# A change to a kernel

A Trainium2 kernel in raw Bass. Each change is traced through the code before it is run; then its result is given, and at the end why.

## The inputs

From the reference program:

~~~python
D_MODEL = 2048
BATCH = 1
SEQ = 256
DEPTH = 1
D_MIX = D_MODEL
HEAD_DIM = 128
ATTN_WIDTH = D_MIX // 2
N_ATTN_HEADS = ATTN_WIDTH // HEAD_DIM
ROPE_DIM = HEAD_DIM // 4
ROPE_THETA = 500000.0
DILATED_PATTERNS = ((128, 1), (512, 4), (2048, 16))
ATTN_BLOCK = 128
RNN_WIDTH = D_MIX - ATTN_WIDTH
RNN_BLOCKS = 16
RNN_BLOCK_DIM = RNN_WIDTH // RNN_BLOCKS
CONV_WIDTH = 4
RGLRU_C = 8.0
PEER_HEADS = 8
PEER_NKEYS = 128
PEER_EXPERTS = PEER_NKEYS * PEER_NKEYS
PEER_TOPK = 16
PEER_KEY_DIM = 128
PEER_TOKEN_BLOCK = 128
PLE_DIM = 256
PROJ_IN = 3 * ATTN_WIDTH + 2 * RNN_WIDTH
EPS = 1e-6
kernel_name = "hybrid_dilated_attn_rglru_peer_block"
_drawn_inputs = setup_inputs
def setup_inputs(seed: int = 0) -> dict:
    key = jax.random.key(seed)
    ks = jax.random.split(key, 26)
    def nrm(k, shape, scale):
        return jax.random.normal(k, shape, jnp.float32) * scale
    def gain(k, shape):
        return 1.0 + 0.05 * jax.random.normal(k, shape, jnp.float32)
    a0 = jax.random.uniform(ks[11], (DEPTH, RNN_WIDTH), jnp.float32, 0.9, 0.999) ** (1.0 / RGLRU_C)
    return {
        "x": nrm(ks[0], (BATCH, SEQ, D_MODEL), 1.0),
        "p": nrm(ks[1], (DEPTH, BATCH, SEQ, PLE_DIM), 1.0),
        "positions": jnp.broadcast_to(jnp.arange(SEQ, dtype=jnp.int32), (BATCH, SEQ)),
        "mix_norm": gain(ks[2], (DEPTH, D_MODEL)),
        "w_in": nrm(ks[3], (DEPTH, D_MODEL, PROJ_IN), D_MODEL ** -0.5),
        "conv_w": nrm(ks[4], (DEPTH, CONV_WIDTH, RNN_WIDTH), CONV_WIDTH ** -0.5),
        "conv_b": nrm(ks[5], (DEPTH, RNN_WIDTH), 0.02),
        "rg_wa": nrm(ks[6], (DEPTH, RNN_BLOCKS, RNN_BLOCK_DIM, RNN_BLOCK_DIM), RNN_BLOCK_DIM ** -0.5),
        "rg_ba": nrm(ks[7], (DEPTH, RNN_WIDTH), 0.02),
        "rg_wx": nrm(ks[8], (DEPTH, RNN_BLOCKS, RNN_BLOCK_DIM, RNN_BLOCK_DIM), RNN_BLOCK_DIM ** -0.5),
        "rg_bx": nrm(ks[9], (DEPTH, RNN_WIDTH), 0.02),
        "rg_lambda": jnp.log(a0) - jnp.log1p(-a0),
        "attn_out_norm": gain(ks[12], (DEPTH, ATTN_WIDTH)),
        "rnn_out_norm": gain(ks[13], (DEPTH, RNN_WIDTH)),
        "w_out": nrm(ks[14], (DEPTH, D_MIX, D_MODEL), D_MIX ** -0.5),
        "ffn_norm": gain(ks[15], (DEPTH, D_MODEL)),
        "peer_wq": nrm(ks[16], (DEPTH, D_MODEL, PEER_HEADS * 2 * PEER_KEY_DIM), D_MODEL ** -0.5),
        "peer_subkeys": nrm(ks[17], (DEPTH, PEER_HEADS, 2, PEER_NKEYS, PEER_KEY_DIM), PEER_KEY_DIM ** -0.5),
        "peer_u": nrm(ks[18], (DEPTH, PEER_EXPERTS, D_MODEL), D_MODEL ** -0.5),
        "peer_v": nrm(ks[19], (DEPTH, PEER_EXPERTS, D_MODEL), 0.5),
        "ple_norm": gain(ks[20], (DEPTH, D_MODEL)),
        "ple_w_gate": nrm(ks[21], (DEPTH, D_MODEL, D_MODEL), D_MODEL ** -0.5),
        "ple_b_gate": nrm(ks[22], (DEPTH, D_MODEL), 0.02),
        "ple_proj": nrm(ks[23], (DEPTH, PLE_DIM, D_MODEL), PLE_DIM ** -0.5),
        "final_norm": gain(ks[24], (D_MODEL,)),
    }
def setup_inputs(seed=0):
    import zlib
    import numpy as np
    out = dict(_drawn_inputs(seed))
    spreads = {}
    factors = {'rg_ba': 6.969, 'rg_bx': 5.321, 'ple_norm': 8.0, 'ple_b_gate': 49.452}
    for name, (base, spread) in spreads.items():
        noise = np.random.default_rng([zlib.crc32(name.encode()), seed]).standard_normal(out[name].shape)
        drawn = base * np.exp(spread * noise) if base else spread * noise
        out[name] = __import__('jax').numpy.asarray(drawn.astype(out[name].dtype))
    for name, factor in factors.items():
        out[name] = (out[name] * factor).astype(out[name].dtype)
    return out
~~~

## The kernel

This version passes the check below. Parts that the changes do not touch are left out, as marked.

~~~python
from contextlib import ExitStack
import numpy as np
import concourse.bass as bass
from concourse import mybir
ALU = mybir.AluOpType
ACT = mybir.ActivationFunctionType
AX_X = mybir.AxisListType.X
F32 = mybir.dt.float32
BF16 = mybir.dt.bfloat16
F32R = mybir.dt.float32r
I32 = mybir.dt.int32
U32 = mybir.dt.uint32
P = 128
S = 256
TB = S // P
D = 2048
KC = D // P
HEADS = 8
A = HEADS * P
RC = 8
ROT = 16
SCALE = float(P) ** -0.5
EPS = 1e-6
TAPS = 4
RGLRU_C = 8.0
PH = 8
HC = 2 * PH
KEYS = 128
TOPK = 16
SLOTS = PH * TOPK
NEG = -3.0e38
MASKED = -1.0e30
UW = 1024
RAW = 8
CV = 4
GE = 8
NG = 128 // GE
AHEAD = 5
U_XR = 0
U_GATE = U_XR + 16
U_QKV = U_GATE + 16
U_OUTR = U_QKV + 48
U_OUTA = U_OUTR + 16
U_WQ = U_OUTA + 16
U_U0 = U_WQ + 32
U_VU = U_U0 + 16 * AHEAD
U_V1 = U_VU + 32 * (NG - AHEAD)
U_PROJ = U_V1 + 16 * AHEAD
U_PLE = U_PROJ + 4
UNITS = U_PLE + 32
M_OUTR, M_OUTA, M_V = 6, 10, 14
M_PROJ = M_V + 4 * NG
M_PLE = M_PROJ + 4
C_MIX, C_FFN, C_PLE = 0, 16, 32
C_GA, C_GR, C_CW, C_CB, C_BA, C_BX, C_LAM = 48, 56, 64, 96, 104, 112, 120
C_FREQ = 128
C_END = 144
TAU = 6.283185307179586
TAU1 = 6.28125
TAU2 = 0.0019350051879882812
TAU3 = 3.019915981956753e-07
ROUND = 12582912.0
def build(nc, stream, x, x_t, positions, cols, masks, w_a, w_x, subkeys, p_t, b_gate, final_norm, iota, ident, g_dram, out):
    ctx = ExitStack()
    with ctx:
        def sb(name, shape, dt=F32):
            return ctx.enter_context(nc.sbuf_tensor(name, shape, dt))
        def sem(name):
            return ctx.enter_context(nc.semaphore(name))
        bank = [ctx.enter_context(nc.psum_tensor(f"bank{i}", [P, 512], F32)) for i in range(8)]
        xop = sb("xop", [P, KC, 2, S], F32R)
        with nc.sbuf_tensor("rtmp", [P, 2, D], F32) as rtmp:
            pass
        with nc.sbuf_tensor("rop", [P, GE, 2, S], F32R) as rop:
            pass
        with nc.sbuf_tensor("hot", [P, 2, 4, P, 8], BF16) as hot:
            pass
        wop = sb("wop", [P, GE, 2, S], F32R)
# ... lines 79 to 83 left out
        arena = sb("arena", [P, 14336])
# ... lines 85 to 87 left out
        ones = sb("ones", [P, P])
        sml = sb("sml", [P, 512])
# ... lines 90 to 95 left out
        bc = sb("bc", [P, S])
        grest = sb("grest", [P, S])
        sqt, sqsum = tmp[:, 0], tmp[:, 1, 0]
        qt, tkw = tmp[:, 0], tmp[:, 1]
        ar = arena
# ... lines 101 to 128 left out
        gt = ar[:, 10240:12288]
# ... lines 130 to 140 left out
        hi_done, lo_done, unit_used = sem("hi_done"), sem("lo_done"), sem("unit_used")
        col_in, const_in, x_in, bd_in, sk_in, late_in = sem("col_in"), sem("const_in"), sem("x_in"), sem("bd_in"), sem("sk_in"), sem("late_in")
# ... lines 143 to 145 left out
        mm_free, st_free, ua_free = sem("mm_free"), sem("st_free"), sem("ua_free")
        ssq_done = sem("ssq_done")
        xt_ready, xt_gain, xt_split = sem("xt_ready"), sem("xt_gain"), sem("xt_split")
# ... lines 149 to 155 left out
        pv_ready, pv_gain, at_split = sem("pv_ready"), sem("pv_gain"), sem("at_split")
# ... lines 157 to 163 left out
        hot_done, g_ready, g_copied = sem("hot_done"), sem("g_ready"), sem("g_copied")
        g_out = [sem("g_out0"), sem("g_out1")]
        g_in, g_used, wexp_done = sem("g_in"), sem("g_used"), sem("wexp_done")
# ... lines 167 to 170 left out
        N_CONST = 4
        block = ctx.enter_context(nc.Block())
        @block.sync
        def _(sp):
            for b in range(RAW):
                if b < 4:
                    sp.dma_start(xtr[:, 4 * b:4 * b + 4, :], x_t[:, 4 * b:4 * b + 4, :]).then_inc(xt_in[b], 16)
                sp.dma_start(raw[:, b, :], stream[b]).then_inc(raw_in[b], 16)
            with sp.Fori(1, UNITS // RAW) as i:
                for b in range(RAW):
                    sp.wait_ge(lo_done, RAW * i + b - RAW + 1)
                    sp.dma_start(raw[:, b, :], stream[RAW * i + b]).then_inc(raw_in[b], 16)
            for n in range(UNITS // RAW * RAW, UNITS):
                sp.wait_ge(lo_done, n - RAW + 1)
                sp.dma_start(raw[:, n % RAW, :], stream[n]).then_inc(raw_in[n % RAW], 16)
            for b in range(TB):
                for e in range(2):
                    sp.wait_ge(y_done, 2 * b + e + 1)
                    sp.dma_start(out[P * b:P * b + P, 1024 * e:1024 * e + 1024],
                                 xs[:, b, 1024 * e:1024 * e + 1024]).then_inc(out_done, 16)
            sp.wait_ge(out_done, 64)
        @block.gpsimd
        def _(pool):
            pool.memset(ones[:], 1.0).then_inc(one_done, 1)
            with pool.Fori(0, UNITS // CV // 2) as i:
                for b in range(2 * CV):
                    pool.wait_ge(hi_done, 2 * CV * i + b + 1)
                    pool.tensor_tensor(lo[:, b % CV, :], raw[:, b, :], hi[:, b % CV, :].bitcast(F32),
                                       ALU.subtract).then_inc(lo_done, 1)
            for n in range(UNITS // (2 * CV) * 2 * CV, UNITS):
                pool.wait_ge(hi_done, n + 1)
                pool.tensor_tensor(lo[:, n % CV, :], raw[:, n % RAW, :], hi[:, n % CV, :].bitcast(F32),
                                   ALU.subtract).then_inc(lo_done, 1)
        @block.scalar
        def _(act):
            made = [0]
            def round_unit(n, k, loop):
                act.wait_ge(raw_in[k], 2 * (n - k) + 16)
                if loop or n >= CV:
                    act.wait_ge(unit_used, n - CV + 1)
                act.activation(hi[:, k % CV, :], raw[:, k, :], ACT.Copy).then_inc(hi_done, 1)
            def round_to(n):
                while made[0] <= min(n, UNITS - 1):
                    round_unit(made[0], made[0] % RAW, False)
                    made[0] += 1
# ... lines 216 to 219 left out
            act.dma_start(iot[:], iota).then_inc(const_in, 16)
            def root(n, at_):
                act.wait_ge(mean_done, n + 1)
                act.activation(at_, at_, ACT.Sqrt).then_inc(root_done, 1)
            def squares(n, m, c):
                act.wait_ge(mm_free, m + 1)
                for b in range(TB):
                    ins = act.activation(junks[n - 1][:, c, b, :], hres[:, b, 512 * c:512 * c + 512], ACT.Square,
                                         accum_out=sml[:, 32 + 4 * b + c:33 + 4 * b + c])
                ins.then_inc(ssq_done, 1)
            def gains(n, c0, ks, src):
                for k in ks:
                    if k % 2 == 0 and n:
                        act.wait_ge(xt_ready, 8 * (n - 1) + k // 2 + 1)
                    if k % 2 == 0 and n != 1 and k >= 4:
                        act.wait_ge(xt_split, 8 * n + k // 2 - 1)
                    act.activation(xg[:, k, :] if n == 1 else tmp[:, k // 2 % 2, k % 2, :], src(k), ACT.Copy,
                                   scale=col[:, c0 + k:c0 + k + 1]).then_inc(xt_gain, 1)
            def turned(k):
                return bank[4 + k // 2 % 4][:, k % 2 * S:k % 2 * S + S]
            act.wait_ge(col_in, 16)
# ... lines 241 to 250 left out
                                  w.rearrange("(c e) i o -> e i c o", e=2)[e]).then_inc(bd_in, 16)
            act.wait_ge(x_in, 32)
            for b in range(TB):
                act.wait_ge(xt_gain, KC)
                act.activation(xs[:, b, :], hres[:, b, :], ACT.Square,
                               accum_out=sml[:, b:b + 1]).then_inc(ssq_done, 1)
            root(0, sml[:, 8:10])
            act.wait_ge(lam_done, 1)
            act.activation(sml[:, 272:280], sml[:, 264:272], ACT.Exp, scale=-1.0).then_inc(rate_exp, 1)
            round_to(U_GATE + 3 + CV - 1)
            for n in range(2 * RC):
                m, c = n // RC, n % RC
                act.wait_ge(bd_ready, n + 1)
# ... lines 264 to 270 left out
            act.activation(ar[:, 12288:14336], ar[:, 12288:14336], ACT.Gelu_apprx_tanh).then_inc(gelu_done, 1)
            def beside(m, u):
                if (m, u) == (0, 1):
                    root(1, naive)
                if (m, u) == (0, 4):
                    act.wait_ge(trig_ready, 1)
                    act.activation(sml[:, 128:192], sml[:, 64:128], ACT.Sin).then_inc(sin_done, 1)
                if (m, u) == (1, 0):
                    act.wait_ge(rm_done, 1)
                    act.dma_start(madd, masks[0]).then_inc(mask_in, 16)
                    act.dma_start(mcnt, masks[1]).then_inc(mask_in, 16)
                if m == 1 and u < 4:
                    for c in (2 * u, 2 * u + 1):
                        act.activation(ig[:, c, :], gate[:, c, :], ACT.Copy,
                                       scale=col[:, C_GR + c:C_GR + c + 1]).then_inc(rm_gain, 1)
                if m == 1 and 4 <= u < 6:
                    o = 1024 * (u - 4)
                    act.activation(rsq[:, o:o + 1024], ar[:, 12288 + o:13312 + o], ACT.Square).then_inc(rm_gain, 1)
                if (m, u) == (2, 4):
                    root(2, sml[:, 26:28])
            for m in range(6):
# ... lines 292 to 294 left out
                act.wait_ge(unit_used, U_QKV + 8 * m + 8)
                for b in range(TB):
                    dst = qk[:, b, 512 * m:512 * m + 512] if m < 4 else vsb[:, b, 512 * (m - 4):512 * (m - 3)]
                    ins = act.activation(dst, bank[m % 2 * 2 + b][:], ACT.Copy, scale=sml[:, 8 + b:9 + b])
                ins.then_inc(mm_free, 1)
            for i in range(HEADS + 3):
                if i < HEADS:
                    round_to(U_OUTR + 2 * i + CV - 1)
                h = i - 1
                if 0 <= h < HEADS:
                    act.wait_ge(nmx_done, h + 1)
                    act.activation(sm[:, h % 2, 0:P], sm[:, h % 2, 0:P], ACT.Exp, scale=SCALE,
                                   bias=sml[:, 16 + 2 * (h % 2):17 + 2 * (h % 2)])
                    act.activation(sm[:, h % 2, P:384], sm[:, h % 2, P:384], ACT.Exp, scale=SCALE,
# ... lines 309 to 316 left out
                if 0 <= h < HEADS:
                    act.wait_ge(pv_ready, h + 1)
                    if h >= 2:
                        act.wait_ge(at_split, h - 1)
                    act.activation(at[:, h % 2, :], bank[7][:, 0:S], ACT.Copy,
                                   scale=col[:, C_GA + h:C_GA + h + 1])
                    act.activation(sqt[:, h % 2, :], bank[7][:, 0:S], ACT.Square).then_inc(pv_gain, 1)
                if i < HEADS:
                    round_to(U_OUTR + 2 * i + 1 + CV - 1)
            root(3, sml[:, 24:26])
            for c in range(4):
                round_to(U_OUTA + 4 * c + 3 + CV - 1)
                squares(1, M_OUTA + c, c)
                if c == 0:
                    act.dma_start(ar[:, 4096:6144], subkeys).then_inc(sk_in, 16)
                if c >= 1:
                    gains(1, C_FFN, range(4 * c - 4, 4 * c), turned)
            gains(1, C_FFN, range(12, 16), turned)
            root(4, sml[:, 10:12])
            round_to(U_WQ + CV - 1)
            for kk in range(KC // 2):
                act.wait_ge(xg_scaled, kk + 1)
                act.activation(xop[:, 2 * kk:2 * kk + 2, 0, :], xg[:, 2 * kk:2 * kk + 2, :], ACT.Copy).then_inc(xg_high, 1)
            for j in range(HC):
                round_to(U_WQ + 2 * j + 1 + CV - 1)
                act.wait_ge(unit_used, U_WQ + 2 * j + 2)
                if j >= 2:
                    act.wait_ge(key_ready, j - 1)
                act.activation(qt[:, j % 2, :], bank[j % 4][:, 0:S], ACT.Copy).then_inc(st_free, 1)
            def gelu_tile(g, j, n0):
                act.wait_ge(unit_used, n0 + 2 * j + 2)
                start = g % AHEAD * (GE * S) + j * S
                act.activation(ar[:, bass.ds(start, S)] if not isinstance(start, int) else ar[:, start:start + S],
                               bank[4 + j % 2][:, 0:S], ACT.Gelu_apprx_tanh).then_inc(ua_free, 1)
            def ahead(g):
                n0 = U_U0 + 2 * GE * g
                for j in range(GE):
                    for e in range(2):
                        off = 2 * j + e + CV - 1
                        round_unit(n0 + off, off % RAW, True)
                    gelu_tile(g, j, n0)
            act.wait_ge(key_ready, HC)
            with act.Fori(0, 2) as g:
                ahead(g)
            act.wait_ge(bm_done, TB)
            act.activation(ex, ex, ACT.Exp).then_inc(eg_done, 1)
            def spread(g, j, first):
                n0, c = U_U0 + 2 * GE * g, GE * (g - 2) + j
                for e in range(2):
                    off = 2 * j + e + CV - 1
                    round_unit(n0 + off, off % RAW, True)
                gelu_tile(g, j, n0)
                b = j % 2
                for s in range(4):
                    act.wait_ge(g_ready, 4 * c + s + 1)
                    if s == 0 and not (first and j < 2):
                        act.wait_ge(g_out[b], 8 * (c - b))
                    act.activation(stg[b].rearrange("p (i t) -> p t i", t=16)[:, 4 * s:4 * s + 4, :],
                                   bank[s][:].rearrange("p (t i) -> p t i", t=4), ACT.Copy).then_inc(g_copied, 1)
                act.wait_ge(g_copied, 4 * c + 4)
                act.dma_start(g_dram[:, :, c * P:c * P + P].rearrange("g p x -> p g x") if isinstance(c, int)
                              else g_dram[:, :, bass.ds(c * P, P)].rearrange("g p x -> p g x"),
                              stg[b].rearrange("p (g x) -> p g x", g=NG)).then_inc(g_out[b], 16)
            for j in range(GE):
                spread(2, j, True)
            for j in range(GE):
                spread(3, j, False)
            act.wait_ge(g_out[0], 128)
            act.wait_ge(g_out[1], 128)
            act.dma_start(gt, g_dram[0]).then_inc(g_in, 16)
            ahead(AHEAD - 1)
            def v_units(n0):
                for off in range(CV - 1, 16 + CV - 1):
                    round_unit(n0 + off, off % RAW, True)
            def next_weights(g):
                act.wait_ge(g_used, g)
                act.dma_start(gt, g_dram[bass.ds(g, 1)].rearrange("g p x -> p (g x)")).then_inc(g_in, 16)
            with act.Fori(0, NG - AHEAD) as g:
                next_weights(g + 1)
# ... lines 396 to 399 left out
                        off = 16 + 2 * j + e + CV - 1
                        round_unit(n0 + off, off % RAW, True)
                    gelu_tile(g + AHEAD, j, n0 + 16)
            with act.Fori(NG - AHEAD, NG - 1) as g:
                next_weights(g + 1)
                v_units(U_V1 + 16 * (g - (NG - AHEAD)))
            for off in range(CV - 1, 16 + CV - 1):
                round_unit(U_V1 + 16 * (AHEAD - 1) + off, off % RAW, False)
            made[0] = U_PROJ + CV - 1
            act.wait_ge(wexp_done, 4 * NG)
            act.dma_start(fnb, final_norm).then_inc(late_in, 16)
            act.dma_start(bias, b_gate).then_inc(late_in, 16)
            for c in range(4):
                squares(2, M_PROJ - 4 + c, c)
                round_to(U_PROJ + c + 1)
            for m in range(4):
                act.wait_ge(unit_used, U_PROJ + m + 1)
                for b in range(TB):
                    ins = act.activation(pp[:, b, 512 * m:512 * m + 512], bank[m % 2 * 2 + b][:], ACT.Copy)
                ins.then_inc(mm_free, 1)
                round_to(U_PROJ + 4 + m)
            gains(2, C_PLE, range(KC), turned)
            root(5, sml[:, 12:14])
            def sigmoids(m):
                act.wait_ge(mm_free, M_PLE + m + 1)
                for b in range(TB):
                    act.activation(sg[:, m % 2, b], sg[:, m % 2, b], ACT.Sigmoid).then_inc(sig_done, 1)
            def last_squares(m):
                for b in range(TB):
                    act.wait_ge(ple_done, 2 * m + b + 1)
                    act.activation(xs[:, b, 512 * m:512 * m + 512], hres[:, b, 512 * m:512 * m + 512], ACT.Square,
                                   accum_out=sml[:, 32 + 4 * b + m:33 + 4 * b + m]).then_inc(ssq_done, 1)
# ... lines 432 to 443 left out
        def _(pe):
            def wide(n, k, pair, x_of, first, last, loop=True):
                pe.wait_ge(lo_done, n + 1)
                for e in range(2):
                    xk = x_of(e)
                    for b in range(TB):
                        acc = bank[2 * pair + b][:]
                        wh, wl = hi[:, k, 512 * e:512 * e + 512], lo[:, k, 512 * e:512 * e + 512]
                        xh, xl = xk[:, 0, P * b:P * b + P], xk[:, 1, P * b:P * b + P]
                        pe.matmul(acc, xh, wh, start=first and e == 0, stop=False)
                        pe.matmul(acc, xh, wl, start=False, stop=False)
                        ins = pe.matmul(acc, xl, wh, start=False, stop=last and e == 1)
                ins.then_inc(unit_used, 1)
            def tall(n, k, acc, half, pairs=None):
                pe.wait_ge(lo_done, n + 1)
                for e in range(8):
                    if pairs is not None and e % 2 == 0:
                        pe.wait_ge(xt_split, pairs + 4 * half + e // 2 + 1)
                    xk = xop[:, 8 * half + e]
                    wh, wl = hi[:, k, P * e:P * e + P], lo[:, k, P * e:P * e + P]
                    pe.matmul(acc, wh, xk[:, 0, :], start=half == 0 and e == 0, stop=False)
                    pe.matmul(acc, wh, xk[:, 1, :], start=False, stop=False)
                    ins = pe.matmul(acc, wl, xk[:, 0, :], start=False, stop=half == 1 and e == 7)
                ins.then_inc(unit_used, 1)
            def chunk(m, n0, units, x_of, loop=False, pair=None, weights=None):
                pair = m % 2 if pair is None else pair
                if loop or m >= 2:
                    pe.wait_ge(mm_free, m - 1)
                for u in range(units):
                    if weights is not None:
                        pe.wait_ge(wexp_done, weights + u + 1)
                    wide(n0 + u, ((n0 if isinstance(n0, int) else 0) + u) % CV, pair, lambda e, u=u: x_of(2 * u + e),
                         u == 0, u == units - 1)
            def turn(n, c):
                for kk in (2 * c, 2 * c + 1):
                    if kk >= 4:
                        pe.wait_ge(xt_gain, 16 * n + 2 * kk - 6)
                    for e in range(2):
                        for b in range(TB):
                            k = 2 * kk + e
                            ins = pe.transpose(bank[4 + kk % 4][:, S * e + P * b:S * e + P * b + P],
                                               hres[:, b, P * k:P * k + P], idn[:])
                    ins.then_inc(xt_ready, 1)
            def broadcast(n):
                pe.wait_ge(diag_done, n + 1)
                if n:
                    pe.wait_ge(xt_gain, 2 * KC)
                for b in range(TB):
                    ins = pe.matmul(bank[7][:, P * b:P * b + P], ones[:], grest[:, P * b:P * b + P], start=True, stop=True)
                ins.then_inc(bc_ready, 1)
            pe.wait_ge(one_done, 1)
            for j in range(2 * RC):
                if j >= 4:
                    pe.wait_ge(st_free, j - 3)
                for u in range(2):
                    tall(U_XR + 2 * j + u, (2 * j + u) % CV, bank[j % 4][:, 0:S], u, 0 if j == 0 else None)
                if j == 1:
                    broadcast(0)
                if j == RC + 1:
                    pe.wait_ge(bd_in, 64)
                    pe.wait_ge(conv_done, 1)
                    for n in range(2 * RC):
                        if n >= 4:
                            pe.wait_ge(gates_done, n - 3)
                        pe.matmul(bank[4 + n % 4][:, 0:S], bd[:, n // RC, n % RC, :], xc[:, n % RC, :],
                                  start=True, stop=True).then_inc(bd_ready, 1)
            pe.wait_ge(st_free, 16)
            chunk(0, U_QKV, 8, lambda k: xop[:, k])
# ... lines 512 to 519 left out
            for m in range(2, 6):
                chunk(m, U_QKV + 8 * m, 8, lambda k: xop[:, k])
            def side_unit(n):
                m, u = n // 4, n % 4
                if u == 0:
                    pe.wait_ge(mm_free, M_OUTR + m - 1)
                wide(U_OUTR + n, n % CV, m % 2, lambda e: rop[:, 2 * u + e], u == 0, u == 3)
            pe.wait_ge(const_in, 16 * N_CONST)
            pe.wait_ge(rnn_split, 1)
            for i in range(HEADS + 3):
                h = i
                if h < HEADS:
# ... lines 532 to 534 left out
                        pe.wait_ge(ht_copied, h)
                    for q in range(2):
                        for b in range(TB):
                            ins = pe.transpose(bank[4][:, S * q + P * b:S * q + P * b + P],
                                               qk[:, b, A * q + P * h:A * q + P * h + P], idn[:])
                    ins.then_inc(ht_ready, 1)
                    side_unit(2 * i)
                h = i - 1
                if 0 <= h < HEADS:
                    pe.wait_ge(ht_copied, h + 1)
                    if h >= 1:
                        pe.wait_ge(sc_read, h)
                    qh, kh = qkt[:, h % 2, 0, :], qkt[:, h % 2, 1, :]
                    pe.matmul(bank[5][:, 0:P], qh[:, 0:P], kh[:, 0:P], start=True, stop=True)
                    pe.matmul(bank[5][:, P:384], qh[:, P:S], kh, start=True, stop=True).then_inc(sc_ready, 1)
                h = i - 2
                if 0 <= h < HEADS:
# ... lines 552 to 558 left out
                if 0 <= h < HEADS:
                    pe.wait_ge(pt_copied, h + 1)
                    pe.wait_ge(mm_free, 6)
                    if h >= 1:
                        pe.wait_ge(pv_gain, h)
                    v0, v1 = (vsb[:, b, P * h:P * h + P] for b in range(TB))
                    pr = pt[:, h % 2, :]
                    pe.matmul(bank[7][:, 0:P], v0, pr[:, 0:P], start=True, stop=True)
                    pe.matmul(bank[7][:, P:S], v0, pr[:, P:S], start=True, stop=False)
                    pe.matmul(bank[7][:, P:S], v1, pr[:, S:384], start=False, stop=True).then_inc(pv_ready, 1)
                if i < HEADS:
                    side_unit(2 * i + 1)
            pe.wait_ge(asum_ready, 1)
            for b in range(TB):
                ins = pe.matmul(bank[7][:, 256 + 2 * b:257 + 2 * b], sqsum[:, P * b:P * b + P], ones[:, 0:1],
                                start=True, stop=True)
            ins.then_inc(asum_out, 1)
            for c in range(4):
                chunk(M_OUTA + c, U_OUTA + 4 * c, 4, lambda k: xop[:, GE + k])
                if c >= 1:
                    pe.wait_ge(mm_free, M_OUTA + c)
                    turn(1, c - 1)
            pe.wait_ge(mm_free, M_V)
            turn(1, 3)
            broadcast(1)
            def key_scores(j):
                pe.wait_ge(st_free, 16 + j + 1)
                if j >= 2:
                    pe.wait_ge(key_read, j - 1)
                for b in range(TB):
                    ins = pe.matmul(bank[6 + j % 2][:, P * b:P * b + P], qt[:, j % 2, P * b:P * b + P],
                                    skey[:, j, :], start=True, stop=True)
                ins.then_inc(key_ready, 1)
            for j in range(HC):
# ... lines 593 to 596 left out
                if j == 0:
                    pe.wait_ge(sk_in, 16)
                if j >= 2:
                    key_scores(j - 2)
            key_scores(HC - 2)
            key_scores(HC - 1)
            def expert_pair(n0, t, each=None):
                for b in range(2):
                    if not isinstance(t, int) or t + b >= 2:
                        pe.wait_ge(ua_free, t + b - 1)
                    for u in range(2):
                        tall(n0 + 2 * b + u, 2 * b + u, bank[4 + b][:, 0:S], u)
                    if each:
                        each(b)
            def spread(c, first):
                for s in range(4):
                    if s % 2 == 0:
                        pe.wait_ge(hot_done, 2 * c + s // 2 + 1)
                    if not first:
                        pe.wait_ge(g_copied, 4 * c + s - 3)
                    for k in range(4):
                        rows = hot[:, s // 2, :, :, 4 * (s % 2) + k]
                        for part in range(3):
                            ins = pe.matmul(bank[s][:, P * k:P * k + P], rows[:, 0], rows[:, 1 + part],
                                            start=part == 0, stop=part == 2)
                    ins.then_inc(g_ready, 1)
# ... lines 623 to 636 left out
            def values(g, n0):
                with pe.Fori(0, 2) as q:
                    for e in range(2):
                        chunk(M_V + 4 * g + 2 * q + e, n0 + 8 * q + 4 * e, 4, lambda k: wop[:, k], True, e,
                              weights=4 * g)
            with pe.Fori(0, NG - AHEAD) as g:
                values(g, U_VU + 32 * g)
                with pe.Fori(0, GE // 2) as q:
                    expert_pair(U_VU + 32 * g + 16 + 4 * q, GE * (g + AHEAD) + 2 * q)
            with pe.Fori(NG - AHEAD, NG) as g:
                values(g, U_V1 + 16 * (g - (NG - AHEAD)))
            for m in range(4):
                chunk(M_PROJ + m, U_PROJ + m, 1, lambda k: pop[:, k])
            for c in range(4):
                turn(2, c)
            pe.wait_ge(xt_split, 24)
            for m in range(4):
                chunk(M_PLE + m, U_PLE + 8 * m, 8, lambda k: xop[:, k])
        @block.vector
        def _(dve):
            steps, issued = [0], [0]
            def link(ins):
                steps[0] = steps[0] + 1
                issued[0] += 1
                ins.then_inc(dve_step, 1)
                dve.wait_ge(dve_step, steps[0])
            def ts(out_, in_, s1, s2, op0, op1=ALU.bypass):
                return dve.tensor_scalar(out_, in_, s1, s2, op0, op1)
            def tt(out_, a_, b_, op):
                return dve.tensor_tensor(out_, a_, b_, op)
            def stt(out_, a_, s_, b_, op0, op1, **kw):
                return dve.scalar_tensor_tensor(out_, a_, s_, b_, op0, op1, **kw)
            def rstd(n, dst, src, width):
                ts(dst, src, 1.0 / width, EPS, ALU.mult, ALU.add).then_inc(mean_done, 1)
                dve.wait_ge(root_done, n + 1)
                link(dve.reciprocal(dst, dst))
            def split_pair(n, kk):
                dve.wait_ge(xt_gain, 16 * n + 2 * kk + 2)
                src = tmp[:, kk % 2]
                link(dve.tensor_copy(xop[:, 2 * kk:2 * kk + 2, 0, :], src))
                tt(xop[:, 2 * kk:2 * kk + 2, 1, :], src, xop[:, 2 * kk:2 * kk + 2, 0, :].bitcast(F32),
                   ALU.subtract).then_inc(xt_split, 1)
            def diagonal(n, r):
                for b in range(TB):
                    ins = ts(grest[:, P * b:P * b + P], idn[:], r[:, b:b + 1], None, ALU.mult)
                ins.then_inc(diag_done, 1)
                dve.wait_ge(bc_ready, n + 1)
                link(dve.tensor_copy(bc[:], bank[7][:, 0:S]))
            def scale_tile(dst, src, sem_):
                tt(dst, src, bc[:], ALU.mult).then_inc(sem_, 1)
            dve.memset(rtmp[:, 1, :], 0.0).then_inc(bd_zero, 1)
            for kk in range(KC // 2):
                split_pair(0, kk)
            dve.wait_ge(col_in, 16)
# ... lines 691 to 714 left out
            def gate_tile(c):
                dve.wait_ge(unit_used, U_GATE + 2 * c + 2)
                scale_tile(gate[:, c, :], bank[c % 4][:, 0:S], st_free)
# ... lines 718 to 784 left out
            rstd(2, rstd_r, sums, A)
            def add_mixed(m, end, r):
                dve.wait_ge(unit_used, end)
                o = 512 * ((m - M_OUTR) % 4)
                for b in range(TB):
                    ins = stt(hres[:, b, o:o + 512], bank[m % 2 * 2 + b][:], r[:, b:b + 1], hres[:, b, o:o + 512],
                              ALU.mult, ALU.add)
                ins.then_inc(mm_free, 1)
            dve.wait_ge(mm_free, 4)
            dve.wait_ge(sin_done, 1)
            for b in range(TB):
# ... lines 796 to 803 left out
                link(tt(x2, x2, cs, ALU.mult))
                tt(x1, x1, t2, ALU.subtract)
                link(tt(x2, x2, t1, ALU.add))
            dve.sem_inc(rope_done, 1)
            dve.wait_ge(mask_in, 32)
            for i in range(HEADS + 3):
                if i in (2, 4, 6, 8):
                    add_mixed(M_OUTR + i // 2 - 1, U_OUTR + 2 * i, rstd_r)
                h = i
                if h < HEADS:
                    dve.wait_ge(ht_ready, h + 1)
                    if h >= 2:
                        dve.wait_ge(sc_ready, h - 1)
                    dve.tensor_copy(ar[:, 6144 + 512 * (h % 2):6656 + 512 * (h % 2)], bank[4][:]).then_inc(ht_copied, 1)
# ... lines 818 to 837 left out
                if 0 <= h < HEADS:
# ... lines 839 to 841 left out
                    else:
                        link(tt(sqsum, sqsum, sqt[:, h % 2, :], ALU.add))
                    link(dve.tensor_copy(xop[:, GE + h, 0, :], at[:, h % 2, :]))
                    tt(xop[:, GE + h, 1, :], at[:, h % 2, :], xop[:, GE + h, 0, :].bitcast(F32),
                       ALU.subtract).then_inc(at_split, 1)
            dve.sem_inc(asum_ready, 1)
            dve.wait_ge(asum_out, 1)
            rstd(3, rstd_a, sums, A)
            for c in range(4):
                add_mixed(M_OUTA + c, U_OUTA + 4 * c + 4, rstd_a)
            def mean_square(r):
                link(dve.tensor_reduce(r, sml[:, 32:40].rearrange("p (b m) -> p b m", b=TB), AX_X, ALU.add))
            dve.wait_ge(ssq_done, 2 + 4)
            mean_square(sml[:, 10:12])
            rstd(4, sml[:, 10:12], sml[:, 10:12], D)
            diagonal(1, sml[:, 10:12])
            for kk in range(KC // 2 + 1):
                if kk < KC // 2:
                    two = xg[:, 2 * kk:2 * kk + 2, :]
                    if kk == 0:
                        dve.wait_ge(xt_gain, 2 * KC)
                    tt(two, two, bc[:].unsqueeze(1).to_broadcast([P, 2, S]), ALU.mult).then_inc(xg_scaled, 1)
                if kk >= 1:
                    dve.wait_ge(xg_high, kk)
                    tt(xop[:, 2 * kk - 2:2 * kk, 1, :], xg[:, 2 * kk - 2:2 * kk, :],
                       xop[:, 2 * kk - 2:2 * kk, 0, :].bitcast(F32), ALU.subtract).then_inc(xt_split, 1)
            def top16(vals, work, last):
                for v, w_, t, ix in vals:
# ... lines 870 to 941 left out
                def over(row):
                    return row.unsqueeze(1).to_broadcast([P, P, 8])
# ... lines 944 to 956 left out
            def weigh(g):
                dve.wait_ge(g_in, 16 * g + 16)
                a4 = ar[:, bass.ds(g % AHEAD * (GE * S), GE * S)].rearrange("p (j c t) -> p j c t", j=GE, t=16)
                tt(a4, a4, gt.rearrange("p (c j t) -> p j c t", j=GE, t=16), ALU.mult).then_inc(g_used, 1)
            def split_weights(g, n0):
                dve.wait_ge(g_used, g + 1)
                w3 = ar[:, bass.ds(g % AHEAD * (GE * S), GE * S)].rearrange("p (j t) -> p j t", t=S)
                for u in range(4):
                    if n0 is not None:
                        dve.wait_ge(unit_used, n0 + u + 1)
                    two = slice(2 * u, 2 * u + 2)
                    link(ts(wop[:, two, 0, :], w3[:, two, :], 1.0, None, ALU.mult))
                    tt(wop[:, two, 1, :], w3[:, two, :], wop[:, two, 0, :].bitcast(F32),
                       ALU.subtract).then_inc(wexp_done, 1)
            def add_values(n0, chunks):
                for c in chunks:
                    dve.wait_ge(unit_used, n0 + 4 * c + 4)
                    for b in range(TB):
                        ins = tt(hres[:, b, 512 * c:512 * c + 512], bank[c % 2 * 2 + b][:],
                                 hres[:, b, 512 * c:512 * c + 512], ALU.add)
                    ins.then_inc(mm_free, 1)
            dve.wait_ge(g_ready, 64)
            dve.wait_ge(ua_free, GE)
            weigh(0)
            split_weights(0, None)
            def between(g, n0, wait):
                add_values(n0, (0, 1))
                if wait:
                    dve.wait_ge(ua_free, GE * (g + 2))
                weigh(g + 1)
                add_values(n0, (2,))
                split_weights(g + 1, n0 + 12)
                add_values(n0, (3,))
# ... lines 990 to 992 left out
                between(g, U_VU + 32 * g, True)
            start = start + 4 * (NG - AHEAD)
            with dve.Fori(NG - AHEAD, NG - 1) as g:
                steps[0] = start + 4 * (g - (NG - AHEAD))
                between(g, U_V1 + 16 * (g - (NG - AHEAD)), False)
            steps[0] = start + 4 * (AHEAD - 1)
            add_values(U_V1 + 16 * (AHEAD - 1), range(4))
            for kk in range(KC // 2):
                split_pair(2, kk)
            dve.wait_ge(ssq_done, 2 + 4 + 4)
            mean_square(sml[:, 12:14])
            rstd(5, sml[:, 12:14], sml[:, 12:14], D)
            dve.wait_ge(late_in, 32)
            for m in range(4):
                dve.wait_ge(unit_used, U_PLE + 8 * m + 8)
                for b in range(TB):
                    ins = stt(sg[:, m % 2, b, :], bank[m % 2 * 2 + b][:], sml[:, 12 + b:13 + b],
                              bias[:, 512 * m:512 * m + 512], ALU.mult, ALU.add)
                ins.then_inc(mm_free, 1)
                for b in range(TB):
                    g_, h_ = sg[:, m % 2, b], hres[:, b, 512 * m:512 * m + 512]
# ... lines 1014 to 1024 left out
_OUT = (1, S, D)
def wide_units(w, n0, n1):
    k, n = w.shape
    t = w.reshape(k // 256, 2, P, n // 512, 512).transpose(3, 0, 2, 1, 4)
    return t.reshape(-1, P, UW)[n0:n1]
def tall_units(w):
    k, n = w.shape
    return w.reshape(k // 1024, 8, P, n // P, P).transpose(3, 0, 2, 1, 4).reshape(-1, P, UW)
def kernel(**inputs):
# ... lines 1034 to 1048 left out
    def by_channel(t):
        return t.reshape(-1, P).T
# ... lines 1051 to 1072 left out
    aps = {n: nc.dram_tensor(f"in_{n}", t.shape, mybir.dt.from_np(t.dtype), kind="ExternalInput").ap()
           for n, t in arrays.items()}
    g_dram = nc.dram_tensor("spread", (NG, P, 16 * P), F32, kind="Internal").ap()
    out = nc.dram_tensor("out", (S, D), F32, kind="ExternalOutput").ap()
# ... lines 1077 to 1080 left out
~~~

## The check

Each version is built for the chip and then run in the instruction-level simulator with its race detector on. The run must end, and the outputs must be finite and agree with the reference within bounds. A version can fail by a data race, a semaphore race, a deadlock, NaN or inf, wrong values, a read of memory that it has not written, or a refusal by the build. The simulator fills memory that was never written with NaN and refuses most reads of bytes that still belong to an earlier tile.

## Change 1, to the kernel above

~~~diff
--- before.py
+++ after.py
@@ -45,7 +45,8 @@
 U_U0 = U_WQ + 32
 U_VU = U_U0 + 16 * AHEAD
 U_V1 = U_VU + 32 * (NG - AHEAD)
-U_PROJ = U_V1 + 16 * AHEAD
+U_LAST = U_V1 + 16 * (AHEAD - 1)
+U_PROJ = U_LAST + 16
 U_PLE = U_PROJ + 4
 UNITS = U_PLE + 32
 M_OUTR, M_OUTA, M_V = 6, 10, 14
@@ -55,11 +56,14 @@
 C_GA, C_GR, C_CW, C_CB, C_BA, C_BX, C_LAM = 48, 56, 64, 96, 104, 112, 120
 C_FREQ = 128
 C_END = 144
+BESIDE2 = (0, 1, 8, 9, 10)
 TAU = 6.283185307179586
 TAU1 = 6.28125
 TAU2 = 0.0019350051879882812
 TAU3 = 3.019915981956753e-07
 ROUND = 12582912.0
+def beside1(i):
+    return i + sum(1 for e in BESIDE2 if e < i)
 def build(nc, stream, x, x_t, positions, cols, masks, w_a, w_x, subkeys, p_t, b_gate, final_norm, iota, ident, g_dram, out):
     ctx = ExitStack()
     with ctx:
@@ -254,6 +258,7 @@
                 act.wait_ge(xt_gain, KC)
                 act.activation(xs[:, b, :], hres[:, b, :], ACT.Square,
                                accum_out=sml[:, b:b + 1]).then_inc(ssq_done, 1)
+                round_to(CV + 2 * b + 1)
             root(0, sml[:, 8:10])
             act.wait_ge(lam_done, 1)
             act.activation(sml[:, 272:280], sml[:, 264:272], ACT.Exp, scale=-1.0).then_inc(rate_exp, 1)
@@ -298,8 +303,8 @@
                     ins = act.activation(dst, bank[m % 2 * 2 + b][:], ACT.Copy, scale=sml[:, 8 + b:9 + b])
                 ins.then_inc(mm_free, 1)
             for i in range(HEADS + 3):
-                if i < HEADS:
-                    round_to(U_OUTR + 2 * i + CV - 1)
+                if i in BESIDE2:
+                    round_to(U_OUTR + beside1(i) + CV - 1)
                 h = i - 1
                 if 0 <= h < HEADS:
                     act.wait_ge(nmx_done, h + 1)
@@ -321,18 +326,21 @@
                     act.activation(at[:, h % 2, :], bank[7][:, 0:S], ACT.Copy,
                                    scale=col[:, C_GA + h:C_GA + h + 1])
                     act.activation(sqt[:, h % 2, :], bank[7][:, 0:S], ACT.Square).then_inc(pv_gain, 1)
-                if i < HEADS:
-                    round_to(U_OUTR + 2 * i + 1 + CV - 1)
-            root(3, sml[:, 24:26])
+                round_to(U_OUTR + beside1(i + 1) - 1 + CV - 1)
             for c in range(4):
-                round_to(U_OUTA + 4 * c + 3 + CV - 1)
-                squares(1, M_OUTA + c, c)
-                if c == 0:
-                    act.dma_start(ar[:, 4096:6144], subkeys).then_inc(sk_in, 16)
-                if c >= 1:
-                    gains(1, C_FFN, range(4 * c - 4, 4 * c), turned)
-            gains(1, C_FFN, range(12, 16), turned)
+                for u in range(4):
+                    round_to(U_OUTA + 4 * c + u + CV - 1)
+                    if (c, u) == (1, 0):
+                        root(3, sml[:, 24:26])
+                    if c >= 1 and u == 1:
+                        squares(1, M_OUTA + c - 1, c - 1)
+                    if c >= 1 and u == 2:
+                        gains(1, C_FFN, range(4 * c - 4, 4 * c), turned)
+            act.dma_start(ar[:, 4096:6144], subkeys).then_inc(sk_in, 16)
+            squares(1, M_OUTA + 3, 3)
+            gains(1, C_FFN, (12, 13), turned)
             root(4, sml[:, 10:12])
+            gains(1, C_FFN, (14, 15), turned)
             round_to(U_WQ + CV - 1)
             for kk in range(KC // 2):
                 act.wait_ge(xg_scaled, kk + 1)
@@ -348,12 +356,14 @@
                 start = g % AHEAD * (GE * S) + j * S
                 act.activation(ar[:, bass.ds(start, S)] if not isinstance(start, int) else ar[:, start:start + S],
                                bank[4 + j % 2][:, 0:S], ACT.Gelu_apprx_tanh).then_inc(ua_free, 1)
-            def ahead(g):
+            def ahead(g, before=None):
                 n0 = U_U0 + 2 * GE * g
                 for j in range(GE):
                     for e in range(2):
                         off = 2 * j + e + CV - 1
                         round_unit(n0 + off, off % RAW, True)
+                    if j == 0 and before is not None:
+                        before()
                     gelu_tile(g, j, n0)
             act.wait_ge(key_ready, HC)
             with act.Fori(0, 2) as g:
@@ -381,10 +391,11 @@
                 spread(2, j, True)
             for j in range(GE):
                 spread(3, j, False)
-            act.wait_ge(g_out[0], 128)
-            act.wait_ge(g_out[1], 128)
-            act.dma_start(gt, g_dram[0]).then_inc(g_in, 16)
-            ahead(AHEAD - 1)
+            def first_weights():
+                act.wait_ge(g_out[0], 128)
+                act.wait_ge(g_out[1], 128)
+                act.dma_start(gt, g_dram[0]).then_inc(g_in, 16)
+            ahead(AHEAD - 1, first_weights)
             def v_units(n0):
                 for off in range(CV - 1, 16 + CV - 1):
                     round_unit(n0 + off, off % RAW, True)
@@ -403,22 +414,26 @@
             with act.Fori(NG - AHEAD, NG - 1) as g:
                 next_weights(g + 1)
                 v_units(U_V1 + 16 * (g - (NG - AHEAD)))
-            for off in range(CV - 1, 16 + CV - 1):
-                round_unit(U_V1 + 16 * (AHEAD - 1) + off, off % RAW, False)
-            made[0] = U_PROJ + CV - 1
+            made[0] = U_LAST + CV - 1
+            for c in range(4):
+                for u in range(4):
+                    round_to(U_LAST + 4 * c + u + CV - 1)
+                    if c >= 1 and u == 1:
+                        squares(2, M_PROJ - 4 + c - 1, c - 1)
+                    if c >= 1 and u == 2:
+                        gains(2, C_PLE, range(4 * c - 4, 4 * c), turned)
             act.wait_ge(wexp_done, 4 * NG)
             act.dma_start(fnb, final_norm).then_inc(late_in, 16)
             act.dma_start(bias, b_gate).then_inc(late_in, 16)
-            for c in range(4):
-                squares(2, M_PROJ - 4 + c, c)
-                round_to(U_PROJ + c + 1)
+            squares(2, M_PROJ - 1, 3)
             for m in range(4):
+                round_to(U_PROJ + m + CV - 1)
                 act.wait_ge(unit_used, U_PROJ + m + 1)
                 for b in range(TB):
                     ins = act.activation(pp[:, b, 512 * m:512 * m + 512], bank[m % 2 * 2 + b][:], ACT.Copy)
                 ins.then_inc(mm_free, 1)
-                round_to(U_PROJ + 4 + m)
-            gains(2, C_PLE, range(KC), turned)
+                if m == 1:
+                    gains(2, C_PLE, range(12, KC), turned)
             root(5, sml[:, 12:14])
             def sigmoids(m):
                 act.wait_ge(mm_free, M_PLE + m + 1)
@@ -465,7 +480,7 @@
                     pe.matmul(acc, wh, xk[:, 1, :], start=False, stop=False)
                     ins = pe.matmul(acc, wl, xk[:, 0, :], start=False, stop=half == 1 and e == 7)
                 ins.then_inc(unit_used, 1)
-            def chunk(m, n0, units, x_of, loop=False, pair=None, weights=None):
+            def chunk(m, n0, units, x_of, loop=False, pair=None, weights=None, beside=None):
                 pair = m % 2 if pair is None else pair
                 if loop or m >= 2:
                     pe.wait_ge(mm_free, m - 1)
@@ -474,7 +489,10 @@
                         pe.wait_ge(wexp_done, weights + u + 1)
                     wide(n0 + u, ((n0 if isinstance(n0, int) else 0) + u) % CV, pair, lambda e, u=u: x_of(2 * u + e),
                          u == 0, u == units - 1)
+                    if u == 1 and beside is not None:
+                        beside()
             def turn(n, c):
+                pe.wait_ge(mm_free, (M_V, M_PROJ)[n - 1] - 3 + c)
                 for kk in (2 * c, 2 * c + 1):
                     if kk >= 4:
                         pe.wait_ge(xt_gain, 16 * n + 2 * kk - 6)
@@ -487,9 +505,9 @@
             def broadcast(n):
                 pe.wait_ge(diag_done, n + 1)
                 if n:
-                    pe.wait_ge(xt_gain, 2 * KC)
+                    pe.wait_ge(xt_gain, KC + 10)
                 for b in range(TB):
-                    ins = pe.matmul(bank[7][:, P * b:P * b + P], ones[:], grest[:, P * b:P * b + P], start=True, stop=True)
+                    ins = pe.matmul(bank[4][:, P * b:P * b + P], ones[:], grest[:, P * b:P * b + P], start=True, stop=True)
                 ins.then_inc(bc_ready, 1)
             pe.wait_ge(one_done, 1)
             for j in range(2 * RC):
@@ -497,8 +515,8 @@
                     pe.wait_ge(st_free, j - 3)
                 for u in range(2):
                     tall(U_XR + 2 * j + u, (2 * j + u) % CV, bank[j % 4][:, 0:S], u, 0 if j == 0 else None)
-                if j == 1:
-                    broadcast(0)
+                    if (j, u) == (3, 0):
+                        broadcast(0)
                 if j == RC + 1:
                     pe.wait_ge(bd_in, 64)
                     pe.wait_ge(conv_done, 1)
@@ -538,7 +556,8 @@
                             ins = pe.transpose(bank[4][:, S * q + P * b:S * q + P * b + P],
                                                qk[:, b, A * q + P * h:A * q + P * h + P], idn[:])
                     ins.then_inc(ht_ready, 1)
-                    side_unit(2 * i)
+                if i in BESIDE2:
+                    side_unit(beside1(i))
                 h = i - 1
                 if 0 <= h < HEADS:
                     pe.wait_ge(ht_copied, h + 1)
@@ -566,19 +585,18 @@
                     pe.matmul(bank[7][:, 0:P], v0, pr[:, 0:P], start=True, stop=True)
                     pe.matmul(bank[7][:, P:S], v0, pr[:, P:S], start=True, stop=False)
                     pe.matmul(bank[7][:, P:S], v1, pr[:, S:384], start=False, stop=True).then_inc(pv_ready, 1)
-                if i < HEADS:
-                    side_unit(2 * i + 1)
+                side_unit(beside1(i + 1) - 1)
+            def attended(k):
+                pe.wait_ge(at_split, k + 1)
+                return xop[:, GE + k]
+            chunk(M_OUTA, U_OUTA, 4, attended)
             pe.wait_ge(asum_ready, 1)
             for b in range(TB):
                 ins = pe.matmul(bank[7][:, 256 + 2 * b:257 + 2 * b], sqsum[:, P * b:P * b + P], ones[:, 0:1],
                                 start=True, stop=True)
             ins.then_inc(asum_out, 1)
-            for c in range(4):
-                chunk(M_OUTA + c, U_OUTA + 4 * c, 4, lambda k: xop[:, GE + k])
-                if c >= 1:
-                    pe.wait_ge(mm_free, M_OUTA + c)
-                    turn(1, c - 1)
-            pe.wait_ge(mm_free, M_V)
+            for c in range(1, 4):
+                chunk(M_OUTA + c, U_OUTA + 4 * c, 4, lambda k: xop[:, GE + k], beside=lambda: turn(1, c - 1))
             turn(1, 3)
             broadcast(1)
             def key_scores(j):
@@ -643,15 +661,20 @@
                 values(g, U_VU + 32 * g)
                 with pe.Fori(0, GE // 2) as q:
                     expert_pair(U_VU + 32 * g + 16 + 4 * q, GE * (g + AHEAD) + 2 * q)
-            with pe.Fori(NG - AHEAD, NG) as g:
+            with pe.Fori(NG - AHEAD, NG - 1) as g:
                 values(g, U_V1 + 16 * (g - (NG - AHEAD)))
+            for c in range(4):
+                chunk(M_PROJ - 4 + c, U_LAST + 4 * c, 4, lambda k: wop[:, k], weights=4 * (NG - 1),
+                      beside=(lambda: turn(2, c - 1)) if c else None)
             for m in range(4):
                 chunk(M_PROJ + m, U_PROJ + m, 1, lambda k: pop[:, k])
-            for c in range(4):
-                turn(2, c)
-            pe.wait_ge(xt_split, 24)
+                if m == 1:
+                    turn(2, 3)
+            def gained(k):
+                pe.wait_ge(xt_split, 16 + k // 2 + 1)
+                return xop[:, k]
             for m in range(4):
-                chunk(M_PLE + m, U_PLE + 8 * m, 8, lambda k: xop[:, k])
+                chunk(M_PLE + m, U_PLE + 8 * m, 8, gained)
         @block.vector
         def _(dve):
             steps, issued = [0], [0]
@@ -681,7 +704,7 @@
                     ins = ts(grest[:, P * b:P * b + P], idn[:], r[:, b:b + 1], None, ALU.mult)
                 ins.then_inc(diag_done, 1)
                 dve.wait_ge(bc_ready, n + 1)
-                link(dve.tensor_copy(bc[:], bank[7][:, 0:S]))
+                link(dve.tensor_copy(bc[:], bank[4][:, 0:S]))
             def scale_tile(dst, src, sem_):
                 tt(dst, src, bc[:], ALU.mult).then_inc(sem_, 1)
             dve.memset(rtmp[:, 1, :], 0.0).then_inc(bd_zero, 1)
@@ -807,8 +830,9 @@
             dve.sem_inc(rope_done, 1)
             dve.wait_ge(mask_in, 32)
             for i in range(HEADS + 3):
-                if i in (2, 4, 6, 8):
-                    add_mixed(M_OUTR + i // 2 - 1, U_OUTR + 2 * i, rstd_r)
+                for m in range(3):
+                    if beside1(i) >= 4 * m + 4 > beside1(i - 1):
+                        add_mixed(M_OUTR + m, U_OUTR + 4 * m + 4, rstd_r)
                 h = i
                 if h < HEADS:
                     dve.wait_ge(ht_ready, h + 1)
@@ -845,6 +869,7 @@
                     tt(xop[:, GE + h, 1, :], at[:, h % 2, :], xop[:, GE + h, 0, :].bitcast(F32),
                        ALU.subtract).then_inc(at_split, 1)
             dve.sem_inc(asum_ready, 1)
+            add_mixed(M_OUTR + 3, U_OUTR + 16, rstd_r)
             dve.wait_ge(asum_out, 1)
             rstd(3, rstd_a, sums, A)
             for c in range(4):
@@ -858,8 +883,7 @@
             for kk in range(KC // 2 + 1):
                 if kk < KC // 2:
                     two = xg[:, 2 * kk:2 * kk + 2, :]
-                    if kk == 0:
-                        dve.wait_ge(xt_gain, 2 * KC)
+                    dve.wait_ge(xt_gain, KC + 2 * kk + 2)
                     tt(two, two, bc[:].unsqueeze(1).to_broadcast([P, 2, S]), ALU.mult).then_inc(xg_scaled, 1)
                 if kk >= 1:
                     dve.wait_ge(xg_high, kk)
@@ -996,9 +1020,13 @@
                 steps[0] = start + 4 * (g - (NG - AHEAD))
                 between(g, U_V1 + 16 * (g - (NG - AHEAD)), False)
             steps[0] = start + 4 * (AHEAD - 1)
-            add_values(U_V1 + 16 * (AHEAD - 1), range(4))
-            for kk in range(KC // 2):
-                split_pair(2, kk)
+            for c in range(4):
+                add_values(U_LAST, (c,))
+                if c >= 1:
+                    split_pair(2, 2 * c - 2)
+                    split_pair(2, 2 * c - 1)
+            split_pair(2, 6)
+            split_pair(2, 7)
             dve.wait_ge(ssq_done, 2 + 4 + 4)
             mean_square(sml[:, 12:14])
             rstd(5, sml[:, 12:14], sml[:, 12:14], D)
~~~

### Trace

1. Hunks in order.
- `U_LAST`=640 is introduced; `U_PROJ`=656 and `UNITS` are unchanged.
- `BESIDE2`, `beside1` respace the 16 side units.
- ACT: extra `round_to` beside the x squares; a new rounding schedule in the head loop; out-projection root/squares/gains move inside the unit loop; `sk_in` DMA is later; `gains` 14,15 follow `root(4)`.
- ACT: `first_weights` moves into `ahead(4)`; the last V group is unrolled with squares/gains(2) inside it; the PROJ loop gains k=12..15 at m=1.
- PE: `chunk(beside=)`, `turn` waits on `mm_free`, `broadcast` uses bank 4, broadcast(0) follows unit 6, `attended`, last V group unrolled, turn(2,*) interleaved, `gained`.
- DVE: bc read from bank 4, `add_mixed` respaced, `xg` waits per pair, split_pair(2) interleaved.

2. Does `beside1` cover all units? For i=0..11 it gives 0,2,4,5,6,7,8,9,10,12,14,16. PE issues 0,1 | 2,3 | 4 | 5 | 6 | 7 | 8 | 9 | 10,11 | 12,13 | 14,15: sixteen, in order. DVE's condition fires at i=2 (4>=4>2), i=6 (8>=8>7), i=9 (12>=12>10), each after the PE trip that ends the chunk. Unit 8 waits `mm_free` 7 (given at DVE i=2), unit 12 waits 8 (DVE i=6). Chunk 9 is drained by the `add_mixed` after `asum_ready`.

3. Can ACT's rounding lock the head loop? `round_unit` needs `unit_used` >= n-3. At i=9 start, unit U_OUTR+15 needs U_OUTR+12, i.e. unit 11, end of PE trip 8. At i=9 end, U_OUTR+16 needs unit 12, mid PE trip 9. Trip i waiting on the end of PE trip i-1 is the dependence the printed stages allow, since PE stage h=i-3 uses `pt_copied`. Its producer and part of the softmax are left out (309-316, 818-837). In the printed part nothing points backwards. After i=10 `made` stands past U_OUTA+2, and c=0 continues at U_OUTA+3.

4. First-stage deadlock: broadcast(0) now follows unit 6. ACT rounds 4,5 (needs `unit_used` 2) and 6,7 (needs 4) before `root(0)`. Units 0..3 need only xop pairs, already gained (`wait_ge(xt_gain, KC)`). Then PE reaches unit 6 and waits `diag_done`, which follows `root(0)`. No cycle. The broadcast sits between halves of bank 3's accumulation, but writes bank 4; a start clears bits only in its own bank, by the Trainium skill's PSUM page. Bank 4's next writer, the gate matmuls, waits `conv_done`. The `conv_done` producer is left out; it must depend on DVE scaling, which uses `bc`, because `xr` is scaled after the linked bank-4 copy.

5. Out projection, chunk 10: `attended(k)` waits `at_split` k+1 once per operand, evaluated in `wide`. Bank pair 0 needs `mm_free` 9, DVE i=9. Then asum waits `asum_ready`; every earlier bank 7 read is behind `pv_gain`. ACT `root(3)` at (1,0) follows rounding U_OUTA+7, needing chunk 10 finished. PE then asum, DVE rstd(3), ACT root, DVE add_mixed(10) to `mm_free` 11. PE's chunk 11 only needs 10, given by the moved add_mixed(9). turn(1,0) waits 14-3+0=11. Closes.

6. Middle trip c=2: ACT squares(1,11,1) wait 12; turn(1,1) waits 12 and writes banks 6,7. Bank 7's `sums` were read by DVE before `mm_free` 11. c=3: kk=4 waits `xt_gain` 18, i.e. k=0,1 read from bank 4. ACT gains 8..11 follow. Each lambda names c but is called inside its own iteration, so late binding does no harm.

7. broadcast(1) in bank 4: its former tenant is k=8,9, counts 25 and 26; `wait_ge(xt_gain, KC + 10)` is 26. Exact. PE issued turn(1,3) before it, so gains 14,15 get `xt_ready` 8 although ACT stands behind `root(4)`. DVE needs root 5, then bc; `xg` waits are 18,20,...,32, each pair's own gains. Do key scores overwrite bank 6 or 7 too early? ACT's qt copy (`st_free`) follows gains 14,15 on its FIFO, and `xg_scaled` 8 needs 32 before the xop high copies finish. Closed.

8. `sk_in` DMA goes later than before, still ahead of PE's `wait_ge(sk_in, 16)`, and ACT reaches it needing only PE units before the wait. `first_weights` after two roundings needs only the g_out counts 128; PE does not wait on it. DVE's weigh(0) waits `g_in`.

9. Last V group. The second Fori ends having rounded U_V1+48+18=U_LAST+2; `made` = U_LAST+3. 640 is a multiple of 8, so raw, hi and PE slots agree. M_PROJ=78: chunk 74 uses pair 0, as `c % 2` on DVE. `weights=60` gives waits 61..64.

10. Interleave, c=1: PE units 4,5 then turn(2,0), waiting 75, given by add_values(0). ACT gains 0..3 need `xt_ready` 9,10. DVE add_values(1) waits units 6,7, rounded at (0,3) and (1,0) before ACT's block; then splits 0,1. c=2: gains 4..7 need `xt_split` 17,18, from those splits. c=3: turn(2,2) needs `xt_gain` 34,36; gains 8..11 need 19,20 (splits 2,3). Units 14,15 were rounded at (2,3) and (3,0). No cycle. xop is last read by expert pairs earlier in PE's queue, before the `xt_ready` that leads to the split.

11. Do banks 4,5 still hold gelu input at turn(2,0)? The units PE consumed afterwards were rounded by ACT after those gelus, so `lo_done` orders them.

12. Is `mm_free` 78 ambiguous, since ACT also increments it for PROJ? ACT performs `squares(2, M_PROJ - 1, 3)` first, waiting 78, so its increments follow DVE's. The PLE increments by DVE need units rounded after ACT's last PROJ copy (U_PLE+3 onward). Ordered.

13. PROJ: turn(2,3) after m=1 waits 78 and gains 38, 40. ACT's gains 12..15 at m=1 need `xt_ready` 15,16 and splits 21,22, made after add_values(3). Splits 6,7 then feed `gained` 23,24. `root(5)` needs ssq 10, complete. `made` is U_PLE+2 rather than +3; later roundings are cumulative but in left-out lines.

14. Could earlier squares(2) overwrite live data? `junks` and `pop` placements are left out. mm_free 75 implies all `wexp_done` 64, so arena weights are dead; wop is still being read, and whether `junks[1]` lies there is not shown. `pop` beside early xop splits is likewise unseen. No printed line shows an overlap.

15. Forecast: every printed count closes and no wait cycle appears. The riskiest new access is broadcast(1) into bank 4, closed by `pe.wait_ge(xt_gain, KC + 10)`. The residual danger is a data race through a hidden alias of `junks[1]` or `pop`, then a deadlock in left-out rounding. The forecast is a pass.

Verdict before the run: it passes the check (chance of passing: 77 in 100).

### Result

The version passed the check.

## Why change 1 passed

A near version failed with a data race:

~~~text
RaceCondition: Single-core race (core 0)
WRITE(arena) without proper synchronization with prior op READ(arena) that updates g_out0 to 128, but this WRITE only waited on g_out0 >= 112. The prior op is SDMA packets on HWDGE queue of Activation (qActDynamicHW) engines 0,1,2,3,4,5,6,7,8,9,10,11,12,13,14,15 (#28 on engine 0).
Prior Instruction I-1409 : ACT DMACopy wait:S[g_copied]>=60 out=[dt.float32@spread_set+1792:[[2048, 128], [262144, 16], [1, 128]]] in=[dt.float32@arena_set+8192:[[14336, 128], [128, 16], [1, 128]]] queue=qActDynamicHW mode=Copy oob_is_err=True cce_op=AluOpType.bypass single_packet=False ant_dge_precooked=True  update:S[g_out0]+=16
[cut]
~~~

From that version to this one:

~~~diff
--- before.py
+++ after.py
@@ -357,5 +357,5 @@
                 act.activation(ar[:, bass.ds(start, S)] if not isinstance(start, int) else ar[:, start:start + S],
                                bank[4 + j % 2][:, 0:S], ACT.Gelu_apprx_tanh).then_inc(ua_free, 1)
-            def ahead(g, beside=None):
+            def ahead(g, before=None):
                 n0 = U_U0 + 2 * GE * g
                 for j in range(GE):
@@ -363,7 +363,7 @@
                         off = 2 * j + e + CV - 1
                         round_unit(n0 + off, off % RAW, True)
+                    if j == 0 and before is not None:
+                        before()
                     gelu_tile(g, j, n0)
-                    if j == 1 and beside is not None:
-                        beside()
             act.wait_ge(key_ready, HC)
             with act.Fori(0, 2) as g:
~~~

The change moves the `g_out` waits from before `ahead(AHEAD - 1)` into `first_weights`, so any arena write placed ahead of them is the danger. `gelu_tile` for group 4 starts at 4·2048 = 8192 and writes `ar[:, 8192:10240]` over eight tiles. The message shows a DMA reading `arena_set+8192`, 16·128 = 2048 columns: the first staging buffer, read by the last even spread, c = 14 (`g_copied` 60 = 4·14+4). Eight such DMAs bring `g_out0` to 128. The last wait inside `spread` is 8·(14−0) = 112, the value in the message.

The near version called `beside()` after `gelu_tile` for j = 1, so tiles 0 and 1 (columns 8192 to 8703) were written after a wait for only 112. The message's writer is cut; it is likely the tile j = 0.

Here `before()` stands ahead of `gelu_tile(g, j, n0)` at j = 0. Only two `round_unit` calls, which write `hi`, pass the waits for 128. In the kernel before the change, both waits preceded the whole call.

The deciding rule comes from the message and the Trainium skill's DMA page: a DMA's bytes are released by its full completion count. Issue from the ACT queue does not order the later ACT write.

On a chip. No chip run of this version is shown, and a pass in the simulator leaves that open.

The trace in hindsight. The forecast was right. One clause of step 13 is false: after the PROJ loop `made` is U_PLE+3 where it was U_PLE+4, since `round_to(n)` leaves `made[0]` at n+1; U_PLE+2 is the last unit rounded. Nothing in the forecast depended on it. The other counts in steps 2 to 13 recount correctly. The step nearest the decisive place was 8: it checked that "first_weights after two roundings needs only the g_out counts 128", which excludes deadlock, but never asked which arena bytes `gelu_tile` writes or what those waits protect. Step 15 named `broadcast(1)` in bank 4 as riskiest; the near run broke elsewhere. Step 3 rested partly on left-out softmax lines, step 4 on the left-out `conv_done` producer, step 13 on left-out later roundings, and step 14 left `junks` and `pop` open. The pass settles those doubts for the simulator only.

To carry over. When a wait for DMA completion is moved into a later call, list every write now issued before it and compare its bytes with the buffer that the last DMA still reads; an earlier wait one DMA short does not cover it.
